# Earlier preparation of split weight blocks in the projection and linear stages, and a new distribution of the gathered context-expert rows over the projection's 44 blocks

A Trainium2 kernel in raw Bass, reviewed for correctness before it was run.

## The reference

~~~python
import math
import jax
import jax.numpy as jnp
from jax import lax
import numpy as np
D_MODEL = 1024
BATCH = 1
SEQ = 512
DEPTH = 2
GRID_W = 64
CTX_LEN = 256
EPS = 1e-6
RET_HEADS = 8
RET_DV = D_MODEL // RET_HEADS
RET_DK = RET_DV // 2
RET_CHUNK = 128
ROPE_BASE = 10000.0
CONF_WIDTH = D_MODEL // 2
CONF_TAPS = 31
HY_WIDTH = D_MODEL // 2
HY_ORDER = 2
HY_SHORT_TAPS = 3
HY_BANDS = 16
HY_EMB = 2 * HY_BANDS + 1
HY_HIDDEN = 64
HY_DECAY_SHORT_PCT = 0.3
HY_DECAY_LONG_PCT = 1.5
HY_DECAY_TARGET = 1e-2
PEER_HEADS = 8
PEER_NKEYS = 128
PEER_EXPERTS = PEER_NKEYS * PEER_NKEYS
PEER_DKEY = D_MODEL // PEER_HEADS
PEER_TOPK = 16
PEER_TOKEN_BLOCK = 128
N_BRANCH = 3
OFF_Q = 0
OFF_K = OFF_Q + RET_HEADS * RET_DK
OFF_V = OFF_K + RET_HEADS * RET_DK
OFF_G = OFF_V + RET_HEADS * RET_DV
OFF_CONF = OFF_G + RET_HEADS * RET_DV
OFF_HY = OFF_CONF + 2 * CONF_WIDTH
OFF_GATE = OFF_HY + (HY_ORDER + 1) * HY_WIDTH
IN_COLS = OFF_GATE + N_BRANCH * D_MODEL
kernel_name = "hybrid_retention_conformer_hyena_peer_dit"
def rms_norm(x, gain):
    xf = x.astype(jnp.float32)
    y = xf * lax.rsqrt(jnp.mean(xf * xf, axis=-1, keepdims=True) + EPS)
    return (y * gain.astype(jnp.float32)).astype(x.dtype)
def modulate(h, shift, scale):
    return h * (1 + scale) + shift
def adaln(cvec, w, b):
    m = (jax.nn.silu(cvec) @ w + b)[:, None, :]
    return jnp.split(m, 6, axis=-1)
def depthwise_conv(x, w, b):
    taps = w.shape[0]
    left = (taps - 1) // 2
    y = lax.conv_general_dilated(
        x, w[:, None, :].astype(x.dtype), window_strides=(1,),
        padding=[(left, taps - 1 - left)],
        dimension_numbers=('NWC', 'WIO', 'NWC'),
        feature_group_count=x.shape[-1])
    return y + b.astype(x.dtype)
def split_heads(a, d):
    return a.astype(jnp.float32).reshape(a.shape[0], a.shape[1], -1, d)
def grid_rope_angles(rows):
    rr, cc = jnp.meshgrid(jnp.arange(rows, dtype=jnp.float32),
                          jnp.arange(GRID_W, dtype=jnp.float32), indexing='ij')
    row = rr.reshape(-1)
    col = cc.reshape(-1)
    n_freq = RET_DK // 4
    inv = ROPE_BASE ** (-jnp.arange(n_freq, dtype=jnp.float32) / n_freq)
    ang = jnp.concatenate([row[:, None] * inv, col[:, None] * inv], axis=-1)
    return jnp.cos(ang), jnp.sin(ang)
def apply_rope(x, cos, sin):
    xp = x.reshape(x.shape[:-1] + (-1, 2))
    x0, x1 = xp[..., 0], xp[..., 1]
    c = cos[None, :, None, :]
    s = sin[None, :, None, :]
    return jnp.stack([x0 * c - x1 * s, x0 * s + x1 * c], axis=-1).reshape(x.shape)
def retention_chunkwise(q, k, v, log_g, s0):
    B, L, H, dk = q.shape
    dv = v.shape[-1]
    C = RET_CHUNK
    n = L // C
    qc = q.reshape(B, n, C, H, dk)
    kc = k.reshape(B, n, C, H, dk)
    vc = v.reshape(B, n, C, H, dv)
    idx = jnp.arange(C, dtype=jnp.float32)
    diff = idx[:, None] - idx[None, :]
    dmask = jnp.where(diff[None] >= 0,
                      jnp.exp(jnp.maximum(diff, 0.0)[None] * log_g[:, None, None]), 0.0)
    scores = jnp.einsum('bnihd,bnjhd->bnhij', qc, kc) * dmask
    intra = jnp.einsum('bnhij,bnjhe->bnihe', scores, vc)
    k_dec = kc * jnp.exp((C - 1 - idx)[:, None] * log_g[None, :])[:, :, None]
    chunk_kv = jnp.einsum('bnjhd,bnjhe->nbhde', k_dec, vc)
    g_chunk = jnp.exp(C * log_g)[None, :, None, None]
    def step(s, kv):
        return g_chunk * s + kv, s
    _, s_before = lax.scan(step, s0, chunk_kv)
    q_dec = qc * jnp.exp((idx + 1)[:, None] * log_g[None, :])[:, :, None]
    cross = jnp.einsum('bnihd,nbhde->bnihe', q_dec, s_before)
    return (intra + cross).reshape(B, L, H, dv)
def retention_final_states(k, v, log_g):
    L = k.shape[1]
    t = jnp.arange(L, dtype=jnp.float32)
    wf = jnp.exp((L - 1 - t)[:, None] * log_g[0][None, :])
    wb = jnp.exp(t[:, None] * log_g[1][None, :])
    s_f = jnp.einsum('blhd,lh,blhe->bhde', k, wf, v)
    s_b = jnp.einsum('blhd,lh,blhe->bhde', k, wb, v)
    return s_f, s_b
def bidir_retention(q, k, v, log_g, s0_f, s0_b):
    o_f = retention_chunkwise(q, k, v, log_g[0], s0_f)
    fl = lambda a: jnp.flip(a, axis=1)
    o_b = fl(retention_chunkwise(fl(q), fl(k), fl(v), log_g[1], s0_b))
    return o_f + o_b
def retention_branch(q, k, v, g, s0_f, s0_b, lp):
    o = bidir_retention(q, k, v, lp['log_g'], s0_f, s0_b)
    mu = jnp.mean(o, axis=-1, keepdims=True)
    var = jnp.mean(jnp.square(o - mu), axis=-1, keepdims=True)
    o = (o - mu) * lax.rsqrt(var + EPS)
    o = o.reshape(o.shape[0], o.shape[1], -1) * lp['ret_gn_g'].astype(jnp.float32)
    return (o.astype(g.dtype) * jax.nn.silu(g)) @ lp['w_br_ret']
def conformer_branch(pc, lp):
    a, b = jnp.split(pc, 2, axis=-1)
    h = depthwise_conv(a * jax.nn.sigmoid(b), lp['conf_dw_w'], lp['conf_dw_b'])
    hf = h.astype(jnp.float32)
    mu = jnp.mean(hf, axis=-1, keepdims=True)
    var = jnp.mean(jnp.square(hf - mu), axis=-1, keepdims=True)
    hn = (hf - mu) * lax.rsqrt(var + EPS) * lp['conf_ln_g'].astype(jnp.float32) + lp['conf_ln_b'].astype(jnp.float32)
    return jax.nn.silu(hn).astype(pc.dtype) @ lp['w_br_conf']
def hyena_filters(L, lp):
    f32 = jnp.float32
    t = jnp.arange(L, dtype=f32)
    t_norm = t / max(L - 1, 1)
    w_ang = 2.0 * math.pi * t / L
    bands = jnp.linspace(1e-4, HY_BANDS - 1, HY_BANDS, dtype=f32)
    feat = jnp.concatenate([t_norm[:, None], jnp.cos(w_ang[:, None] * bands),
                            -jnp.sin(w_ang[:, None] * bands)], axis=-1)
    freq = lp['hy_freq'].astype(f32)
    h = jnp.sin(freq * (feat @ lp['hy_w1'].astype(f32) + lp['hy_b1'].astype(f32)))
    h = jnp.sin(freq * (h @ lp['hy_w2'].astype(f32) + lp['hy_b2'].astype(f32)))
    h = (h @ lp['hy_w3'].astype(f32) + lp['hy_b3'].astype(f32)).reshape(L, HY_ORDER, 2, HY_WIDTH)
    deltas = jnp.abs(jnp.linspace(math.log(HY_DECAY_TARGET) / HY_DECAY_LONG_PCT,
                                  math.log(HY_DECAY_TARGET) / HY_DECAY_SHORT_PCT, HY_WIDTH, dtype=f32))
    window = jnp.exp(-t_norm[:, None] * deltas[None, :])
    h = h * window[:, None, None, :]
    h_fwd = h[:, :, 0]
    h_bwd = h[:, :, 1]
    taps = jnp.concatenate([h_fwd, jnp.zeros_like(h_fwd[:1]), jnp.flip(h_bwd[1:], axis=0)], axis=0)
    taps = taps * lax.rsqrt(jnp.sum(taps * taps, axis=0, keepdims=True) + EPS)
    return jnp.fft.rfft(taps, axis=0)
def hyena_branch(ph, filt_fft, lp):
    L = ph.shape[1]
    ph = depthwise_conv(ph, lp['hy_short_w'], lp['hy_short_b'])
    v, x1, x2 = jnp.split(ph, 3, axis=-1)
    z = v.astype(jnp.float32)
    bias = lp['hy_bias'].astype(jnp.float32)
    for o, gate in enumerate((x1, x2)):
        zf = jnp.fft.rfft(z, n=2 * L, axis=1)
        y = jnp.fft.irfft(zf * filt_fft[None, :, o, :], n=2 * L, axis=1)[:, :L]
        z = gate.astype(jnp.float32) * (y + z * bias[o])
    return z.astype(ph.dtype) @ lp['w_br_hy']
def mixer_block(p, s0_f, s0_b, rope, filt_fft, lp):
    q = split_heads(p[..., OFF_Q:OFF_K], RET_DK)
    k = split_heads(p[..., OFF_K:OFF_V], RET_DK) * RET_DK ** -0.5
    v = split_heads(p[..., OFF_V:OFF_G], RET_DV)
    if rope is not None:
        q = apply_rope(q, rope[0], rope[1])
        k = apply_rope(k, rope[0], rope[1])
    b_ret = retention_branch(q, k, v, p[..., OFF_G:OFF_CONF], s0_f, s0_b, lp)
    b_conf = conformer_branch(p[..., OFF_CONF:OFF_HY], lp)
    b_hy = hyena_branch(p[..., OFF_HY:OFF_GATE], filt_fft, lp)
    g_ret, g_conf, g_hy = jnp.split(jax.nn.sigmoid(p[..., OFF_GATE:]), N_BRANCH, axis=-1)
    return (g_ret * b_ret + g_conf * b_conf + g_hy * b_hy) @ lp['w_out']
def peer_ffn(h, w_q, sub_keys, u_tab, v_tab):
    B, L, D = h.shape
    T = B * L
    ht = h.reshape(T, D)
    q = (ht @ w_q).astype(jnp.float32).reshape(T, PEER_HEADS, 2, PEER_DKEY // 2)
    s = jnp.einsum('thpd,hpkd->thpk', q, sub_keys.astype(jnp.float32))
    s_top, i_top = lax.top_k(s, PEER_TOPK)
    cand_s = s_top[:, :, 0, :, None] + s_top[:, :, 1, None, :]
    cand_i = i_top[:, :, 0, :, None] * PEER_NKEYS + i_top[:, :, 1, None, :]
    best_s, best_j = lax.top_k(cand_s.reshape(T, PEER_HEADS, -1), PEER_TOPK)
    experts = jnp.take_along_axis(cand_i.reshape(T, PEER_HEADS, -1), best_j, axis=-1)
    gates = jax.nn.softmax(best_s, axis=-1)
    n_blk = T // PEER_TOKEN_BLOCK
    def expert_block(args):
        hb, eb, gb = args
        a = jnp.einsum('tkd,td->tk', u_tab[eb], hb)
        w = (jax.nn.gelu(a.astype(jnp.float32)) * gb).astype(hb.dtype)
        return jnp.einsum('tk,tkd->td', w, v_tab[eb])
    out = lax.map(expert_block, (ht.reshape(n_blk, PEER_TOKEN_BLOCK, D),
                                 experts.reshape(n_blk, PEER_TOKEN_BLOCK, -1),
                                 gates.reshape(n_blk, PEER_TOKEN_BLOCK, -1)))
    return out.reshape(B, L, D)
def setup_inputs(seed: int = 0) -> dict:
    key = jax.random.key(seed)
    ks = iter(jax.random.split(key, 40))
    def nrm(shape, scale):
        return jax.random.normal(next(ks), shape, jnp.float32) * scale
    D = D_MODEL
    hh = np.arange(RET_HEADS, dtype=np.float64)
    gamma0 = 1.0 - 2.0 ** (-5.0 - hh)
    base_logit = jnp.asarray(np.log(gamma0) - np.log1p(-gamma0), dtype=jnp.float32)
    return {
        'x': nrm((BATCH, SEQ, D), 1.0),
        'c': nrm((BATCH, D), 1.0),
        'ctx': nrm((BATCH, CTX_LEN, D), 1.0),
        'c_ctx': nrm((D,), 1.0),
        'ada_w': nrm((DEPTH, D, 6 * D), 0.5 * D ** -0.5),
        'ada_b': nrm((DEPTH, 6 * D), 0.02),
        'norm1_g': 1.0 + nrm((DEPTH, D), 0.02),
        'norm2_g': 1.0 + nrm((DEPTH, D), 0.02),
        'w_in': nrm((DEPTH, D, IN_COLS), D ** -0.5),
        'ret_decay_logit': base_logit + nrm((DEPTH, 2, RET_HEADS), 0.05),
        'ret_gn_g': 1.0 + nrm((DEPTH, RET_HEADS * RET_DV), 0.02),
        'w_br_ret': nrm((DEPTH, RET_HEADS * RET_DV, D), (RET_HEADS * RET_DV) ** -0.5),
        'conf_dw_w': nrm((DEPTH, CONF_TAPS, CONF_WIDTH), CONF_TAPS ** -0.5),
        'conf_dw_b': nrm((DEPTH, CONF_WIDTH), 0.02),
        'conf_ln_g': 1.0 + nrm((DEPTH, CONF_WIDTH), 0.02),
        'conf_ln_b': nrm((DEPTH, CONF_WIDTH), 0.02),
        'w_br_conf': nrm((DEPTH, CONF_WIDTH, D), CONF_WIDTH ** -0.5),
        'hy_short_w': nrm((DEPTH, HY_SHORT_TAPS, (HY_ORDER + 1) * HY_WIDTH), HY_SHORT_TAPS ** -0.5),
        'hy_short_b': nrm((DEPTH, (HY_ORDER + 1) * HY_WIDTH), 0.02),
        'hy_w1': nrm((DEPTH, HY_EMB, HY_HIDDEN), HY_EMB ** -0.5),
        'hy_b1': nrm((DEPTH, HY_HIDDEN), 0.02),
        'hy_freq': 1.0 + nrm((DEPTH, HY_HIDDEN), 0.1),
        'hy_w2': nrm((DEPTH, HY_HIDDEN, HY_HIDDEN), HY_HIDDEN ** -0.5),
        'hy_b2': nrm((DEPTH, HY_HIDDEN), 0.02),
        'hy_w3': nrm((DEPTH, HY_HIDDEN, 2 * HY_ORDER * HY_WIDTH), HY_HIDDEN ** -0.5),
        'hy_b3': nrm((DEPTH, 2 * HY_ORDER * HY_WIDTH), 0.02),
        'hy_bias': nrm((DEPTH, HY_ORDER, HY_WIDTH), 0.5),
        'w_br_hy': nrm((DEPTH, HY_WIDTH, D), HY_WIDTH ** -0.5),
        'w_out': nrm((DEPTH, D, D), D ** -0.5),
        'peer_wq': nrm((DEPTH, D, PEER_HEADS * PEER_DKEY), D ** -0.5),
        'peer_keys': nrm((DEPTH, PEER_HEADS, 2, PEER_NKEYS, PEER_DKEY // 2), (PEER_DKEY // 2) ** -0.5),
        'peer_u': nrm((DEPTH, PEER_EXPERTS, D), D ** -0.5),
        'peer_v': nrm((DEPTH, PEER_EXPERTS, D), 1.0),
        'final_g': 1.0 + nrm((D,), 0.02),
    }
def reference(x, c, ctx, c_ctx, ada_w, ada_b, norm1_g, norm2_g, w_in, ret_decay_logit, ret_gn_g,
              w_br_ret, conf_dw_w, conf_dw_b, conf_ln_g, conf_ln_b, w_br_conf, hy_short_w, hy_short_b,
              hy_w1, hy_b1, hy_freq, hy_w2, hy_b2, hy_w3, hy_b3, hy_bias, w_br_hy, w_out, peer_wq,
              peer_keys, peer_u, peer_v, final_g):
    L = x.shape[1]
    Lc = ctx.shape[1]
    ROWS = L // GRID_W
    rope = grid_rope_angles(ROWS)
    for l in range(DEPTH):
        last = l == DEPTH - 1
        lp = {
            'log_g': jax.nn.log_sigmoid(ret_decay_logit[l].astype(jnp.float32)),
            'ret_gn_g': ret_gn_g[l], 'w_br_ret': w_br_ret[l],
            'conf_dw_w': conf_dw_w[l], 'conf_dw_b': conf_dw_b[l],
            'conf_ln_g': conf_ln_g[l], 'conf_ln_b': conf_ln_b[l], 'w_br_conf': w_br_conf[l],
            'hy_short_w': hy_short_w[l], 'hy_short_b': hy_short_b[l],
            'hy_w1': hy_w1[l], 'hy_b1': hy_b1[l], 'hy_freq': hy_freq[l],
            'hy_w2': hy_w2[l], 'hy_b2': hy_b2[l], 'hy_w3': hy_w3[l], 'hy_b3': hy_b3[l],
            'hy_bias': hy_bias[l], 'w_br_hy': w_br_hy[l], 'w_out': w_out[l],
        }
        mod = adaln(c, ada_w[l], ada_b[l])
        mod_c = adaln(c_ctx[None, :], ada_w[l], ada_b[l])
        u_c = modulate(rms_norm(ctx, norm1_g[l]), mod_c[0], mod_c[1])
        if last:
            pk_c = u_c @ w_in[l][:, OFF_K:OFF_V]
            pv_c = u_c @ w_in[l][:, OFF_V:OFF_G]
        else:
            p_c = u_c @ w_in[l]
            pk_c = p_c[..., OFF_K:OFF_V]
            pv_c = p_c[..., OFF_V:OFF_G]
        s_f, s_b = retention_final_states(split_heads(pk_c, RET_DK) * RET_DK ** -0.5,
                                          split_heads(pv_c, RET_DV), lp['log_g'])
        u = modulate(rms_norm(x, norm1_g[l]), mod[0], mod[1])
        p = u @ w_in[l]
        x = x + mod[2] * mixer_block(p, s_f, s_b, rope, hyena_filters(L, lp), lp)
        x = x + mod[5] * peer_ffn(modulate(rms_norm(x, norm2_g[l]), mod[3], mod[4]),
                                  peer_wq[l], peer_keys[l], peer_u[l], peer_v[l])
        if not last:
            zero = jnp.zeros_like(s_f)
            ctx = ctx + mod_c[2] * mixer_block(p_c, zero, zero, None, hyena_filters(Lc, lp), lp)
            ctx = ctx + mod_c[5] * peer_ffn(modulate(rms_norm(ctx, norm2_g[l]), mod_c[3], mod_c[4]),
                                            peer_wq[l], peer_keys[l], peer_u[l], peer_v[l])
    return rms_norm(x, final_g)
_drawn_inputs = setup_inputs
def setup_inputs(seed=0):
    import zlib
    import numpy as np
    out = dict(_drawn_inputs(seed))
    spreads = {}
    factors = {'ret_gn_g': 3.674,
     'conf_dw_b': 2.823,
     'conf_ln_g': 3.759,
     'conf_ln_b': 3.597,
     'final_g': 2.863}
    for name, (base, spread) in spreads.items():
        noise = np.random.default_rng([zlib.crc32(name.encode()), seed]).standard_normal(out[name].shape)
        drawn = base * np.exp(spread * noise) if base else spread * noise
        out[name] = jnp.asarray(drawn.astype(out[name].dtype))
    for name, factor in factors.items():
        out[name] = (out[name] * factor).astype(out[name].dtype)
    return out
~~~

## The kernel before

This version passed the check below.

Parts that the change does not touch are left out, as marked.

~~~python
import math
from contextlib import ExitStack
import numpy as np
import concourse.bass as bass
from concourse import mybir
F32 = mybir.dt.float32
U32 = mybir.dt.uint32
F32R = mybir.dt.float32r
BF16 = mybir.dt.bfloat16
ALU = mybir.AluOpType
ACT = mybir.ActivationFunctionType
AX = mybir.AxisListType
ds = bass.ds
P = 128
D = 1024
KC = D // P
SEQ, CTX = 512, 256
DEPTH = 2
EPS = 1e-6
GRID_W = 64
HEADS, DK, DV = 8, 64, 128
TAPS, HALF = 31, 15
CW = HW = 512
CT4 = CW // P
EMB, HID = 33, 64
NK = 128
TOPK = 16
NMIX, NQ = 92, 8
LOW = -3.0e38
# ... lines 30 to 35 left out
NPAR = _at
class Count:
    def __init__(self, nc, stack, name):
        self.sem = stack.enter_context(nc.semaphore(name))
# ... lines 40 to 44 left out
def build(nc, xT, cT, ctxT, final_g, ada, mix, peer_u, peer_uv, peer_rows, peer_v, par, hw1, hw2, hw3, keys, k_mats, k_rope,
          k_dec, k_decc, k_feat_x, k_feat_c, k_win_x, k_win_c, k_dft_x, k_dft_c, out):
    stack = ExitStack()
    with stack:
        M0 = -(-(14208 + NPAR + 265) // 8) * 8
        kept = stack.enter_context(nc.sbuf_tensor("kept", [P, M0], F32))
        sb_at = nc.sbuf_base - 4 * M0
        arena = stack.enter_context(nc.sbuf_tensor("arena", [P, 53200 - M0], F32))
        ps = stack.enter_context(nc.psum_tensor("psum", [P, 8, 512], F32))
        spec_d = nc.dram_tensor("spec_scratch", (2, 2, P, 4 * 2 * 512), F32, kind="Internal").ap()
        gate_d = nc.dram_tensor("gate_scratch", (NK, P, SEQ), F32, kind="Internal").ap()
        ctx_rows_d = nc.dram_tensor("ctx_rows_scratch", (2, P, D), F32, kind="Internal").ap()
        ctx_ids_d = nc.dram_tensor("ctx_ids_scratch", (2, P, P), U32, kind="Internal").ap()
        ctx_gates_d = nc.dram_tensor("ctx_gates_scratch", (2, P, P), F32, kind="Internal").ap()
# ... lines 59 to 106 left out
        T_OF = {"X": SEQ, "C": CTX}
# ... lines 108 to 125 left out
        SEG = {"X": 0, "C": 1}
# ... lines 127 to 191 left out
        def act_round(act, x, hi):
            for kc in range(x.shape[1]):
                act.activation(hi[:, kc, :], x[:, kc, :], ACT.Copy).then_inc(act_a.sem, 1)
        def dve_rest(dve, x, hi, lo, n):
            for kc in range(x.shape[1]):
                dve.wait_ge(act_a.sem, act_a.at(n + kc + 1))
                last = dve.tensor_tensor(lo[:, kc, :], x[:, kc, :], hi[:, kc, :].bitcast(F32), ALU.subtract)
            last.then_inc(dve_a.sem, 1)
        def act_round_block(act, hi2, j, n, k):
            act.wait_ge(loaded[k % 4].sem, loaded[k % 4].at(4 * j + (16 * (k // 4) + 16)))
            act.wait_ge(blocks_done.sem, blocks_done.at(j + (k - 1)))
            act.activation(hi2[:, k % 2, :], ring[:, k % 4, :], ACT.Copy).then_inc(block_hi.sem, 1)
        def dve_rest_block(dve, hi2, n, k):
            dve.wait_ge(block_hi.sem, block_hi.at(n + (k + 1)))
            dve.tensor_tensor(ring_lo[:, k % 4, :], ring[:, k % 4, :], hi2[:, k % 2, :].bitcast(F32), ALU.subtract)\
               .then_inc(block_lo.sem, 1)
        def skewed(eng, n, prepare, finish, begun, more, unrolled=False):
            if not begun:
                prepare(0, 0)
            if unrolled:
                for i in range(n // 4 - 1):
                    for k in range(4):
                        prepare(4 * i, k + 1)
                        finish(i, k)
            elif n > 4:
                with eng.Fori(0, n // 4 - 1) as i:
                    for k in range(4):
                        prepare(4 * i, k + 1)
                        finish(i, k)
            for k in range(4):
                if k < 3 or more:
                    prepare(n - 4, k + 1)
                finish(n // 4 - 1, k)
        def skewed_after_norm(n, prepare, finish):
            for j in range(n):
                if 2 < j + 1 < n:
                    prepare(4 * ((j + 1) // 4), (j + 1) % 4)
                finish(j // 4, j % 4)
        def pe_split_block(pe, hi2, first, n0, j, k, x, T):
            pe.wait_ge(block_lo.sem, block_lo.at(j + (n0 + k + 1)))
            pe.wait_ge(bank_free.sem, bank_free.at(j + (first + k + 1)))
            for kc in range(KC):
                c = slice(kc * P, (kc + 1) * P)
                last = pe_products(pe, ps[:, k, 0:T], (hi2[:, k % 2, c], ring_lo[:, k, c]),
                                   (x[0][:, kc, :], x[1][:, kc, :]), kc == 0, kc == KC - 1)
            last.then_inc(blocks_done.sem, 1)
        def pe_split_linear(pe, hi2, first, n0, n, x, T):
            with pe.Fori(0, n // 4) as i:
                for k in range(4):
                    pe_split_block(pe, hi2, first, n0, 4 * i, k, x, T)
        def pe_linear_after_norm(pe, hi2, n, x, T):
            for j in range(2, n):
                pe_split_block(pe, hi2, 0, 0, 4 * (j // 4), j % 4, x, T)
        ctx_weight = area(M0 + 38312, P)
        ctx_id = area(M0 + 38160, P).bitcast(U32)
        ctx_gate = area(M0 + 38032, P)
        ctx_h = area(M0 + 37008, D)
        ctx_out = area(8192, D)
        def gather_ctx(pool, table, bufs, first, end, freed=0):
            for q in range(end - first):
                if q >= len(bufs):
                    pool.wait_ge(ctx_free.sem, ctx_free.at(freed + q - len(bufs) + 1))
                pool.indirect_dma_start(bufs[q % len(bufs)], None, table,
                                        bass.IndirectOffsetOnAxis(ap=ctx_id[:, first + q:first + q + 1], axis=0))\
                    .then_inc(ctx_rows_in[q % len(bufs)].sem, 16)
        def rows_landed(dve, bufs, start, q, before):
            k = (q - start) % len(bufs)
            turns = (q - start) // len(bufs) + 1 + len(range(k, start, len(before or bufs)))
            dve.wait_ge(ctx_rows_in[k].sem, ctx_rows_in[k].at(16 * turns))
# ... lines 261 to 265 left out
        def ctx_adds(dve, bufs, start, first, end, before=None):
            for q in range(first, end):
                x = rows_landed(dve, bufs, start, q, before)
                dve.drain()
                dve.scalar_tensor_tensor(ctx_out, x, ctx_weight[:, q:q + 1], ctx_out, ALU.mult, ALU.add).then_inc(ctx_free.sem, 1)
        def shares(total, parts, first=0):
            at = [first + total * n // parts for n in range(parts + 1)]
            return list(zip(at, at[1:]))
# ... lines 274 to 283 left out
        def load_filter_features(sp, s):
            T = T_OF[s]
# ... lines 286 to 328 left out
        def pe_ada_columns(pe, x):
            for c in range(3):
                pe.wait_ge(rows_out.sem, rows_out.at(x + (c + 1)))
                for k in range(4):
                    last = pe.matmul(ada_columns[:, ds(8 * x + (8 * c + 2 * k), 2)],
                                     ada_rows[0:2, c, k * P:(k + 1) * P], ident[0:2, 0:2], start=True, stop=True)
                last.then_inc(columns_done.sem, 1)
        def pe_ada(pe, x):
# ... lines 337 to 416 left out
        def stage_filters(l, s):
            L = T_OF[s]
# ... lines 419 to 440 left out
            MAGIC, TWO_PI = 12582912.0, 2.0 * math.pi
            HI = float(np.float32(6.28125))
            LO = TWO_PI - HI
            with nc.Block() as block:
# ... lines 445 to 454 left out
                def _(pe):
# ... lines 456 to 461 left out
                    pe.wait_ge(filter_in[0].sem, filter_in[0].at(ready))
                    pe.matmul(ps[0:HID, 4, 0:L], w1[0:EMB, :], feat[0:EMB, :], start=True, stop=True).then_inc(pe_a.sem, 1)
                    pe.wait_ge(act_a.sem, act_a.at(1))
                    pe.matmul(ps[0:HID, 5, 0:L], w2[0:HID, :], h1[0:HID, :], start=True, stop=True).then_inc(pe_a.sem, 1)
                    pe.wait_ge(act_a.sem, act_a.at(2))
                    for n in range(nt):
                        for q in range(4):
# ... lines 469 to 471 left out
                            pe.matmul(ps[:, q, :], h2[0:HID + 1, n * P:(n + 1) * P], w3[0:HID + 1, q * 512:(q + 1) * 512],
                                      start=True, stop=True).then_inc(pe_a.sem, 1)
                        if n > 0:
                            energies(n - 1)
# ... lines 476 to 507 left out
                def _(dve):
# ... lines 509 to 546 left out
                    for o in range(2):
                        for kt in range(ne):
                            for r in range(2):
# ... lines 550 to 557 left out
                                j += 1
            if not (l == 0 and s == "C"):
                filter_in[0].add(ready)
            for c in filter_in[1:]:
# ... lines 562 to 572 left out
        def stage_norm(s, norm, dst, rs):
            T = T_OF[s]
# ... lines 575 to 606 left out
        def stage_norm_split(s, norm, dst, rs, x, split):
            T = T_OF[s]
# ... lines 609 to 666 left out
        def places(s):
            T = T_OF[s]
# ... lines 669 to 676 left out
            m["g"] = area(b + 12288, 8 * T)
            m["cp"] = area(b + 16384, 4, T + 2 * HALF)
            m["hc"] = area(b + 18552, 4, T)
            m["hp"] = area(b + 20600, 12, T + 2)
            m["hp_flat"] = flat(b + 20600, 6168)
            m["rest"] = r = b + 26768
            m["ret"] = b + 18552
            m["project_split"] = (split_tensor("pu_hi" + s, r, KC, T), split_tensor("pu_lo" + s, r + 4096, KC, T),
                                  split_tensor("p_ring_hi" + s, r + 8192, 2, 1024))
            m["merge_split"] = (split_tensor("mu_hi" + s, b + 8192, KC, T), split_tensor("mu_lo" + s, b + 12288, KC, T),
                                split_tensor("m_ring_hi" + s, b + 16384, 2, 1024))
            m["branch_split"] = (split_tensor("hc_hi" + s, r + 2048, 4, T), split_tensor("hc_lo" + s, b + 20600, 4, T),
                                 split_tensor("z_hi" + s, r + 4096, 4, T), split_tensor("z_lo" + s, b + 22648, 4, T))
            return m
        both = {s: places(s) for s in ("C", "X")}
        r = both["X"]["rest"]
        late_ctx = dict(both["C"], u=area(r, 8, CTX), qk=area(r + 8192, 8 * CTX), rest=r + 10240, v=area(M0 + 18552, 2, 1024),
                        project_split=(split_tensor("pu_hi_late", r + 2048, KC, CTX), split_tensor("pu_lo_late", r + 4096, KC, CTX),
                                       split_tensor("p_ring_hi_late", r + 6144, 2, 1024)))
        def stage_project(s, m, full, beside=None):
            T, nt = m["T"], m["nt"]
            n_qk = 8 if full else 4
            total = 44 if full else 12
            off = 0 if full else 4
            tmp = area(m["ret"], 4, T)
            qk, v, g = m["qk"], m["v"], m["g"]
            u_hi, u_lo, hi2 = m["project_split"]
            head_sum = lt[:, 3:5, 0:nt]
            bufs = [area(M0 + 20600 + 1024 * k, D) for k in range(6)]
            late = [area(m["ret"] + 1024 * k, D) for k in range(2)]
            if beside == "adds":
                late = [area(6144, D), area(7168, D)] + late
            table = peer_v if beside == "adds" else peer_rows
            LATE = 30 if beside == "adds" else 14
            EARLY = P - LATE
            parts_of = shares(24, 8) + shares(40, 8, 24) + shares(24, 8, 64) + shares(EARLY - 88, 8, 88) + shares(LATE, 12, EARLY)
            with nc.Block() as block:
                @block.sync
                def _(sp):
                    if beside:
                        sp.dma_start(ctx_id, ctx_ids_d[1]).then_inc(ctx_in.sem, 16)
                        if beside == "adds":
                            sp.dma_start(ctx_gate, ctx_gates_d[1]).then_inc(ctx_in.sem, 16)
                        else:
                            sp.dma_start(ctx_h, ctx_rows_d[1]).then_inc(ctx_in.sem, 16)
                    load_ahead(sp, total)
                if beside:
                    @block.gpsimd
                    def _(pool):
                        pool.wait_ge(ctx_in.sem, ctx_in.at(32))
                        gather_ctx(pool, table, bufs, 0, EARLY)
                        pool.wait_ge(bank_free.sem, bank_free.at(32 + (5 if beside == "adds" else 4)))
                        gather_ctx(pool, table, late, EARLY, P, EARLY)
                @block.tensor
                def _(pe):
                    pe_linear_after_norm(pe, hi2, n_qk, (u_hi, u_lo), T)
                    with pe.Fori(0, 2) as i:
                        for k in range(4):
                            pe.wait_ge(loaded[k].sem, loaded[k].at(16 * i + (4 * n_qk + 16)))
                            pe.wait_ge(bank_free.sem, bank_free.at(4 * i + (n_qk + k + 1)))
                            for tt in range(nt):
                                for kc in range(KC):
                                    last = pe.matmul(ps[:, k, tt * P:(tt + 1) * P], m["u"][:, kc, tt * P:(tt + 1) * P],
                                                     ring[:, k, kc * P:(kc + 1) * P], start=kc == 0, stop=kc == KC - 1)
                            last.then_inc(blocks_done.sem, 1)
                    if full:
                        pe_split_linear(pe, hi2, 16, 8, 28, (u_hi, u_lo), T)
                @block.scalar
                def _(act):
                    def rounder(first, n0):
                        return lambda j, k: act_round_block(act, hi2, j + first, n0, k)
                    def sigmoid(first):
                        def finish(i, k):
                            act.wait_ge(blocks_done.sem, blocks_done.at(4 * i + (first + k + 1)))
                            act.wait_ge(bank_free.sem, bank_free.at(4 * i + (first + k + 1)))
                            act.activation(tmp[:, k, :], ps[:, k, 0:T], ACT.Sigmoid).then_inc(gate_ready.sem, 1)
                        return finish
                    def nothing(i, k):
                        pass
                    if beside == "adds":
                        act.activation(ctx_weight, ctx_weight, ACT.Gelu_apprx_tanh).then_inc(ctx_gelu.sem, 1)
                    skewed_after_norm(n_qk, rounder(0, 0), nothing)
                    if full:
                        skewed(act, 8, rounder(16, 8), sigmoid(16), False, True)
                        glu = sigmoid(24)
                        skewed(act, 8, rounder(24, 16), lambda i, k: glu(i, k) if k % 2 else None, True, True)
                        skewed(act, 12, rounder(32, 24), nothing, True, False)
                @block.vector
                def _(dve):
                    def rest(n0):
                        return lambda j, k: dve_rest_block(dve, hi2, j + n0, k)
                    def keep_qk(i, k):
                        dve.wait_ge(blocks_done.sem, blocks_done.at(4 * i + (k + 1)))
                        dve.tensor_copy(qk[:, ds(4 * T * i + (off + k) * T, T)], ps[:, k, 0:T]).then_inc(bank_free.sem, 1)
                    def keep_v(i, k):
                        dve.wait_ge(blocks_done.sem, blocks_done.at(4 * i + (n_qk + k + 1)))
                        x = ps[:, k, 0:T].rearrange("p (a b) -> p a b", b=P)
                        dve.tensor_reduce(head_sum[:, k % 2], x, AX.X, ALU.add)
                        dve.drain()
                        dve.scalar_tensor_tensor(v[:, :, ds(4 * P * i + k * P, P)], head_sum[:, k % 2].unsqueeze(2).broadcast_to([P, nt, P]),
                                                 -1.0 / DV, x, ALU.mult, ALU.add).then_inc(bank_free.sem, 1)
                    def keep_g(i, k):
                        dve.wait_ge(gate_ready.sem, gate_ready.at(4 * i + (k + 1)))
                        dve.tensor_tensor(g[:, ds(4 * T * i + k * T, T)], ps[:, k, 0:T], tmp[:, k, :], ALU.mult)\
                           .then_inc(bank_free.sem, 1)
                    cp_flat = m["cp"].rearrange("p a b -> p (a b)")
                    cstep = T + 2 * HALF
                    def keep_glu(i, k):
                        if k % 2:
                            dve.wait_ge(gate_ready.sem, gate_ready.at(2 * i + (8 + (k + 1) // 2)))
                            dve.tensor_tensor(cp_flat[:, ds(2 * cstep * i + (k // 2) * cstep + HALF, T)],
                                              ps[:, k - 1, 0:T], tmp[:, k, :], ALU.mult).then_inc(bank_free.sem, 2)
                    hp_flat = m["hp"].rearrange("p a b -> p (a b)")
                    hstep = T + 2
                    def with_ctx(keep, first):
                        def finish(i, k):
                            keep(i, k)
                            at, end = parts_of[first + 4 * i + k]
                            work = ctx_adds if beside == "adds" else ctx_dots
                            if first < 32:
                                work(dve, bufs, 0, at, end)
                            else:
                                work(dve, late, EARLY, at, end, bufs)
                        return finish if beside else keep
                    def keep_hp(i, k):
                        dve.wait_ge(blocks_done.sem, blocks_done.at(4 * i + (32 + k + 1)))
                        dve.tensor_copy(hp_flat[:, ds(4 * hstep * i + k * hstep + 1, T)], ps[:, k, 0:T]).then_inc(bank_free.sem, 1)
                    if beside:
                        dve.wait_ge(ctx_in.sem, ctx_in.at(32))
                    if beside == "adds":
                        dve.memset(ctx_out, 0.0)
                        dve.wait_ge(ctx_gelu.sem, ctx_gelu.at(1))
                        dve.tensor_tensor(ctx_weight, ctx_weight, ctx_gate, ALU.mult)
                        dve.drain()
                    skewed_after_norm(n_qk, rest(0), with_ctx(keep_qk, 0))
                    if beside:
                        for n in range(8):
                            with_ctx(keep_v, 8)(n // 4, n % 4)
                    else:
                        with dve.Fori(0, 2) as i:
                            for k in range(4):
                                keep_v(i, k)
                    if full:
                        dve.memset(m["cp"][:, :, 0:HALF], 0.0)
                        dve.memset(m["cp"][:, :, HALF + T:], 0.0)
                        skewed(dve, 8, rest(8), with_ctx(keep_g, 16), False, True, beside)
                        skewed(dve, 8, rest(16), with_ctx(keep_glu, 24), True, True, beside)
                        dve.drain()
                        dve.memset(m["hp"][:, :, 0:1], 0.0)
                        dve.memset(m["hp"][:, :, T + 1:], 0.0)
                        skewed(dve, 12, rest(24), with_ctx(keep_hp, 32), True, False, beside)
                    if s == "C":
                        dve.drain()
                        dve.tensor_copy(ctx_k, qk[:, 4 * T:8 * T].rearrange("p (a b) -> p a b", b=T))
                        dve.tensor_copy(ctx_v, v)
            if full:
                gate_ready.add(12)
            if beside:
                ctx_in.add(32)
                counted_ctx(bufs, EARLY)
                counted_ctx(late, LATE)
            if beside == "adds":
                ctx_gelu.add(1)
            block_hi.add(total - 8)
            block_lo.add(total - 8)
            streamed(total, total)
        def stage_rope(m):
            a = m["rest"]
            cos, sin, t = area(a, 512), area(a + 512, 512), area(a + 1024, 2, 512)
            qk = m["qk"]
            with nc.Block() as block:
                @block.sync
                def _(sp):
                    sp.dma_start(cos, k_rope[0]).then_inc(consts_in.sem, 16)
                    sp.dma_start(sin, k_rope[1]).then_inc(consts_in.sem, 16)
                @block.tensor
                def _(pe):
                    for n in range(8):
                        if n >= 2:
                            pe.wait_ge(dve_a.sem, dve_a.at(n - 1))
                        pe.matmul(ps[:, n % 2, :], rotate, qk[:, n * 512:(n + 1) * 512], start=True, stop=True)\
                          .then_inc(pe_a.sem, 1)
                @block.vector
# ... lines 860 to 871 left out
        def stage_retention(s, m):
            T, nt = m["T"], m["nt"]
            tiles = [("own", j) for j in range(nt)] + ([("ctx", j) for j in range(2)] if s == "X" else [])
            NJ = len(tiles)
            PAIRS = HEADS // 2
            SCORE, OUT, VAR, SPREAD = (0, 1, 2, 3), (4, 5), 6, 7
            a = m["rest"]
            lag, decc = area(a, 896), area(a + 896, 2, 640)
            a += 2176
# ... lines 881 to 892 left out
            SC = DK ** -0.5
            gn = par_of("gn")
            if s == "X":
                EXPONENTS, COMPLETE, ROOT = {1: (0, 1)}, {3: (0,), 4: (1,)}, (2, 5)
                SPREADS, NORMS = {j: (j - 2,) for j in range(2, 6)}, {j: (j - 3,) for j in range(3, 6)}
            else:
                EXPONENTS, COMPLETE, ROOT = {0: (0, 1)}, {1: (0, 1)}, (3, 0)
                SPREADS, NORMS = {1: (0, 1, 2, 3)}, {}
            late_norms = [n for n in range(4) if not any(n in x for x in NORMS.values())]
            def gated_of(head):
                return g[:, T * head:T * head + T]
            with nc.Block() as block:
# ... lines 905 to 958 left out
                def _(pe):
                    def score(i):
# ... lines 961 to 964 left out
                        for h in range(2):
# ... lines 966 to 968 left out
                            else:
                                k = ctx_k[rows, c, jt * P:jt * P + P]
                            pe.matmul(ps[:, SCORE[2 * (i % 2) + h], 0:T], k, qk[rows, c * T:c * T + T], start=True, stop=True)\
                              .then_inc(score_ready.sem, 1)
                    def values(i):
# ... lines 974 to 992 left out
                    def spread(n, row):
# ... lines 994 to 999 left out
                        pe.matmul(ps[:, bank, 0:T], ones[32 * row:32 * row + 1, :], rs[32 * row:32 * row + 1, :],
                                  start=True, stop=True).then_inc(spread_ready.sem, 1)
                    score(0)
                    score(1)
# ... lines 1004 to 1100 left out
        def stage_conformer(s, m):
            T = m["T"]
            a = m["rest"]
            hs = area(a, 12, T)
            tmp, sq, rs = area(a + 6144, 4, T), area(a + 8192, 4, T), area(a + 10240, T)
# ... lines 1106 to 1216 left out
        def stage_hyena(s, m):
            T, nt = m["T"], m["nt"]
            ne, K2 = nt // 2, T // 2
            a = m["rest"]
            hs = area(a, 12, T)
            sums = [area(a + 6144 + 1024 * ne * odd, ne, 2, 512) for odd in range(2)]
# ... lines 1223 to 1234 left out
            with nc.Block() as block:
# ... lines 1236 to 1319 left out
                def _(dve):
                    def combine(u, k):
# ... lines 1322 to 1349 left out
                        elif u == 1:
                            last.then_inc(spectrum_read.sem, 1)
                    def finish(u):
                        o = u // 2
                        for c in range(2):
# ... lines 1355 to 1362 left out
                    for u in range(4):
                        combine(u, 0)
                        if u > 0:
                            finish(u - 1)
                        if ne > 1:
                            combine(u, 1)
                    finish(3)
            consts_in.add(16)
            gates_in[0].add(16 * ne)
# ... lines 1372 to 1381 left out
        def stage_merge_others(s, m):
            T = m["T"]
            z = area(m["rest"], 12, T)[:, 0:4, :]
            tmp = area(m["rest"] + 6144, 4, T)
            part = area(m["rest"] + 8192, 4, T)
            mg = m["merged"].rearrange("p a t -> p (a t)")
            u_hi, u_lo, hi2 = m["merge_split"]
# ... lines 1389 to 1465 left out
        def stage_linear(s, x, split, evacuate, after_norm=False):
            T = T_OF[s]
            x_hi, x_lo, hi2 = split
            with nc.Block() as block:
# ... lines 1470 to 1480 left out
                def _(act):
                    if after_norm:
                        skewed_after_norm(8, lambda j, k: act_round_block(act, hi2, j, 0, k), lambda i, k: None)
                        return
                    act_round(act, x, x_hi)
                    skewed(act, 8, lambda j, k: act_round_block(act, hi2, j, 0, k), lambda i, k: None, False, False)
                @block.vector
                def _(dve):
# ... lines 1489 to 1491 left out
                    if after_norm:
                        skewed_after_norm(8, lambda j, k: dve_rest_block(dve, hi2, j, k), keep)
                        return
                    dve_rest(dve, x, x_hi, x_lo, 0)
                    skewed(dve, 8, lambda j, k: dve_rest_block(dve, hi2, j, k), keep, False, False)
            if not after_norm:
                act_a.add(KC)
                dve_a.add(1)
# ... lines 1500 to 1503 left out
        def stage_out(s, m):
            T = T_OF[s]
# ... lines 1506 to 1510 left out
        def mixer(l, s):
            m = both[s]
            beside = None if s == "C" else "dots" if l < DEPTH - 1 else "adds"
            stage_norm_split(s, 0, m["u"], area(M0 + 8192, T_OF[s]), area(M0 + 8704, KC, T_OF[s]), m["project_split"])
            stage_project(s, m, True, beside)
            if beside == "adds":
                stage_merge_ctx()
                stage_norm_split("C", 0, late_ctx["u"], area(late_ctx["rest"], CTX), area(M0 + 18552, KC, CTX),
                                 late_ctx["project_split"])
                stage_project("C", late_ctx, False)
            if s == "X":
                stage_rope(m)
# ... lines 1523 to 1527 left out
        TOK = SEQ + CTX
# ... lines 1529 to 1533 left out
        DENSE = 3
        TD = DENSE * P
        HALVED = 1
        TD_OF = [TD if l != HALVED else TD - P // 2 for l in range(DEPTH)]
# ... lines 1538 to 1548 left out
        def stage_select(l, s, with_ada):
            T = T_OF[s]
# ... lines 1551 to 1553 left out
            CHUNKS = 32
# ... lines 1555 to 1567 left out
            PAIRS = 7 * TOPK
# ... lines 1569 to 1584 left out
            with nc.Block() as block:
# ... lines 1586 to 1615 left out
                def _(pe):
                    def scores(n, half):
# ... lines 1618 to 1620 left out
                        for h in range(4 * half, 4 * half + 4):
                            last = pe.matmul(ps[:, 2 + (h % 4) // 2, (h % 2) * 256:(h % 2) * 256 + 256], q3[:, h, P * t:P * t + P],
                                             keys_sb[:, h, :], start=True, stop=True)
                        last.then_inc(pe_a.sem, 1)
                    def turn(t):
# ... lines 1626 to 1629 left out
                    def gates(t, n):
# ... lines 1631 to 1634 left out
                        for q in range(4):
                            last = pe.matmul(ps[:, n % 2, q * P:(q + 1) * P], hot_j[n % 3][:, q, :], hot_i[n % 3][:, q, :],
                                             start=True, stop=True)
                        last.then_inc(pe_b.sem, 1)
                    pe.wait_ge(consts_in.sem, consts_in.at(16))
# ... lines 1640 to 1918 left out
        def stage_split(l):
            two = l != HALVED
            T = TD_OF[l]
            twice = area(M0 + 4096, KC, 2, P // 2)
            with nc.Block() as block:
# ... lines 1924 to 1933 left out
                def _(act):
                    for kc in range(KC):
                        act.activation(h_hi[:, kc, T % P:T], ht["X"][:, kc, 0:T - T % P], ACT.Copy).then_inc(act_a.sem, 1)
                    if not two:
                        act.activation(h_hi[:, :, 0:T % P], ht["X"][:, :, T - T % P:T], ACT.Copy).then_inc(act_a.sem, 1)
                    for half in range(2):
                        act.wait_ge(gate_stored[half].sem, gate_stored[half].at(0))
                    act.wait_ge(pe_a.sem, pe_a.at(1))
                    act.activation(h_rows[0], ps[:, 0:2, :].rearrange("p a b -> p (a b)"), ACT.Copy)
                    if not two:
                        act.wait_ge(pe_a.sem, pe_a.at(2))
                        act.activation(h_rows[1], ps[:, 2:4, :].rearrange("p a b -> p (a b)"), ACT.Copy)
                @block.tensor
                def _(pe):
                    for kc in range(KC):
                        last = pe.transpose(ps[:, kc // 4, (kc % 4) * P:(kc % 4 + 1) * P], ht["X"][:, kc, TD:SEQ], ident)
                    last.then_inc(pe_a.sem, 1)
                    if not two:
                        pe.wait_ge(dve_a.sem, dve_a.at(1))
                        for kc in range(KC):
# ... lines 1954 to 1957 left out
                def _(dve):
                    for half in range(2):
                        dve.wait_ge(gate_stored[half].sem, gate_stored[half].at(0))
                    if not two:
                        for r in range(2):
                            last = dve.tensor_copy(twice[:, :, r, :], ht["X"][:, :, T:TD])
# ... lines 1964 to 1974 left out
                    for kc in range(KC):
                        dve.wait_ge(act_a.sem, act_a.at(kc + 1))
                        dve.tensor_tensor(h_lo[:, kc, T % P:T], ht["X"][:, kc, 0:T - T % P], h_hi[:, kc, T % P:T].bitcast(F32), ALU.subtract)
                    if not two:
                        dve.wait_ge(act_a.sem, act_a.at(KC + 1))
                        dve.tensor_tensor(h_lo[:, :, 0:T % P], ht["X"][:, :, T - T % P:T], h_hi[:, :, 0:T % P].bitcast(F32), ALU.subtract)
            act_a.add(KC if two else KC + 1)
            pe_a.add(1 if two else 2)
            if not two:
                dve_a.add(1)
            if two:
                ctx_in.add(48)
        def stage_experts(l):
            halved = l == HALVED
            T = TD_OF[l]
            NBUF = 6 if halved else 4
            PER = 4
# ... lines 1992 to 2006 left out
            def at_most(b, k, n):
                return not isinstance(b, int) or b + k < n
            def past(b, k, n):
                return not isinstance(b, int) or b + k >= n
            with nc.Block() as block:
                @block.sync
# ... lines 2013 to 2051 left out
                def _(pe):
# ... lines 2053 to 2061 left out
                    def outputs(b, k, end):
                        pe.wait_ge(v_split.sem, v_split.at(b + (k + 1)))
                        pe.wait_ge(w_ready.sem, w_ready.at(b + (k + 1)))
                        for q in range(T // P):
                            first = T % P + q * P
                            for half in range(2):
                                c = slice(half * 512, half * 512 + 512)
                                last = pe_products(pe, ps[:, 2 * q + half, :], (w_parts[:, k % 2, first:first + P], w_parts[:, k % 2, TD + first:TD + first + P]),
                                                   (v_ring_hi[:, k % 2, c], ring_lo[:, 2 + k % 2, c]), False, end)
                        if halved:
                            for half in range(2):
                                c = slice(half * 512, half * 512 + 512)
                                pe.matmul(ps[0:P // 2, 4 + half, :], w_parts[:, k % 2, 0:P // 2], ring_lo[:, 2 + k % 2, c],
                                          start=False, stop=False)
                                last = pe.matmul(ps[:, 4 + half, :], w_parts[:, k % 2, TD - P // 2:TD + P // 2], v_ring_hi[:, k % 2, c],
                                                 start=False, stop=end)
                        last.then_inc(o_done.sem, 1)
                    def step(b, k, at):
# ... lines 2080 to 2082 left out
                    for bank in range(2 * DENSE):
                        pe.matmul(ps[:, bank, :], zeros[:, 0:P], zeros, start=True, stop=False)
                    hidden(0, 0)
                    hidden(0, 1)
# ... lines 2087 to 2194 left out
        def stage_merge_experts(l):
# ... lines 2196 to 2198 left out
            with nc.Block() as block:
# ... lines 2200 to 2211 left out
                def _(pe):
                    pe.wait_ge(act_a.sem, act_a.at(DENSE))
                    for n, (s, tiles) in enumerate(parts):
                        for kc in range(KC):
# ... lines 2216 to 2218 left out
                            for t, x in enumerate(tiles):
                                if l == HALVED and t == 2:
                                    for half, y in enumerate((x, o_rows[1])):
                                        at = t * P + half * (P // 2)
                                        pe.matmul(ps[:, kc, at:at + P // 2], y[:, c], fold, start=True, stop=True)
                                else:
                                    last = pe.transpose(ps[:, kc, t * P:(t + 1) * P], x[:, c], ident)
# ... lines 2226 to 2252 left out
        def choose(l, s):
            stage_norm_split(s, 1, ht[s], area(small, T_OF[s]), area(M0 + 16384, KC, T_OF[s]), query_split[s])
            def keep(dve, i, k):
                T = T_OF[s]
                return dve.tensor_copy(qp[:, ds(4 * T * i + k * T, T)], ps[:, k, 0:T])
            stage_linear(s, ht[s], query_split[s], keep, True)
            stage_select(l, s, l < DEPTH - 1 and s == "X")
        def experts(l):
# ... lines 2261 to 2264 left out
        for l in range(DEPTH):
            last = l == DEPTH - 1
            stage_modulation(l)
            if not last:
                stage_filters(l, "C")
            stage_filters(l, "X")
            if not last:
                mixer(l, "C")
                choose(l, "C")
# ... lines 2274 to 2331 left out
def kernel(x, c, ctx, c_ctx, ada_w, ada_b, norm1_g, norm2_g, w_in, ret_decay_logit, ret_gn_g, w_br_ret, conf_dw_w,
# ... lines 2333 to 2336 left out
    A = np.asarray
# ... lines 2338 to 2383 left out
    args = {n: nc.dram_tensor("in_" + n, a.shape, mybir.dt.from_np(a.dtype), kind="ExternalInput").ap()
            for n, a in arrays.items()}
    out = nc.dram_tensor("out_0", (P, KC * SEQ), F32, kind="ExternalOutput").ap()
# ... lines 2387 to 2391 left out
~~~

## The change

The change lets the Vector engine compute the low part of weight block 3 before it evacuates block 0. When context-expert rows are handled beside the projection, it also computes the low part of block 16 before the last value block is evacuated, so that TensorE waits less. The row work is redistributed: none beside the first two blocks, a steady three rows per block through the gate and GLU blocks, and 29 late rows beside the last twelve blocks for both the dot and the add variant.

~~~diff
--- before.py
+++ after.py
@@ -221,11 +221,13 @@
             for k in range(4):
                 if k < 3 or more:
                     prepare(n - 4, k + 1)
                 finish(n // 4 - 1, k)
-        def skewed_after_norm(n, prepare, finish):
+        def skewed_after_norm(n, prepare, finish, begun=False):
+            if not begun:
+                prepare(0, 3)
             for j in range(n):
-                if 2 < j + 1 < n:
+                if 3 < j + 1 < n:
                     prepare(4 * ((j + 1) // 4), (j + 1) % 4)
                 finish(j // 4, j % 4)
         def pe_split_block(pe, hi2, first, n0, j, k, x, T):
             pe.wait_ge(block_lo.sem, block_lo.at(j + (n0 + k + 1)))
@@ -706,11 +708,11 @@
             late = [area(m["ret"] + 1024 * k, D) for k in range(2)]
             if beside == "adds":
                 late = [area(6144, D), area(7168, D)] + late
             table = peer_v if beside == "adds" else peer_rows
-            LATE = 30 if beside == "adds" else 14
+            LATE = 29
             EARLY = P - LATE
-            parts_of = shares(24, 8) + shares(40, 8, 24) + shares(24, 8, 64) + shares(EARLY - 88, 8, 88) + shares(LATE, 12, EARLY)
+            parts_of = 2 * [(0, 0)] + shares(18, 6) + shares(30, 6, 18) + [(48, 51), (51, 51)] + shares(48, 16, 51) + shares(LATE, 12, EARLY)
             with nc.Block() as block:
                 @block.sync
                 def _(sp):
                     if beside:
@@ -800,27 +802,30 @@
                         return finish if beside else keep
                     def keep_hp(i, k):
                         dve.wait_ge(blocks_done.sem, blocks_done.at(4 * i + (32 + k + 1)))
                         dve.tensor_copy(hp_flat[:, ds(4 * hstep * i + k * hstep + 1, T)], ps[:, k, 0:T]).then_inc(bank_free.sem, 1)
+                    rest(0)(0, 3)
                     if beside:
                         dve.wait_ge(ctx_in.sem, ctx_in.at(32))
                     if beside == "adds":
                         dve.memset(ctx_out, 0.0)
                         dve.wait_ge(ctx_gelu.sem, ctx_gelu.at(1))
                         dve.tensor_tensor(ctx_weight, ctx_weight, ctx_gate, ALU.mult)
                         dve.drain()
-                    skewed_after_norm(n_qk, rest(0), with_ctx(keep_qk, 0))
+                    skewed_after_norm(n_qk, rest(0), with_ctx(keep_qk, 0), True)
                     if beside:
                         for n in range(8):
+                            if n == 7:
+                                rest(8)(0, 0)
                             with_ctx(keep_v, 8)(n // 4, n % 4)
                     else:
                         with dve.Fori(0, 2) as i:
                             for k in range(4):
                                 keep_v(i, k)
                     if full:
                         dve.memset(m["cp"][:, :, 0:HALF], 0.0)
                         dve.memset(m["cp"][:, :, HALF + T:], 0.0)
-                        skewed(dve, 8, rest(8), with_ctx(keep_g, 16), False, True, beside)
+                        skewed(dve, 8, rest(8), with_ctx(keep_g, 16), bool(beside), True, beside)
                         skewed(dve, 8, rest(16), with_ctx(keep_glu, 24), True, True, beside)
                         dve.drain()
                         dve.memset(m["hp"][:, :, 0:1], 0.0)
                         dve.memset(m["hp"][:, :, T + 1:], 0.0)
~~~

## The check

The check is the build for the chip, then a run in the instruction-level simulator with its race detector on. The run must end, and the outputs must be finite and agree with the reference within bounds. The ways it can end:

A. it passes
B. a data race: two accesses to the same memory (SBUF, PSUM or DRAM) that nothing orders, a PSUM bank conflict among them
C. a semaphore race: a wait that different increments can meet, or an increment or clear that is not ordered with a wait and can change what the wait sees
D. deadlock or hang: instructions wait on each other for ever, whether the build finds the cycle, the simulator stops, or the run times out
E. NaN or inf turns up in an output or on the way
F. wrong values: finite, but they differ from the reference by more than the check allows
G. a read of memory that was never written or still holds another tile's data, or an access out of bounds
H. the build refuses the kernel: no space, an operand or instruction that the hardware rules do not allow, or a check of the builder such as low-precision accumulation
I. the chip stops the program with an error

## The review, before the run

**Block 3 prepared early.** On ScalarE the order is unchanged, because `finish` is `nothing`. Its rounding of block 3 waits `blocks_done` at 0 + (3 - 1) = 2. Blocks 0 and 1 are multiplied in the norm stage, since `pe_linear_after_norm` starts at 2, so `hi2[:, 1]` is free. VectorE then waits `block_hi` at 4 and writes `ring_lo` slot 3, which has no earlier reader in this stage. Nothing on that path needs `keep_qk(0)`, so there is no cycle. With `n_qk = 4` the loop prepares nothing more. Safe.

**Block 16 prepared early.** `rest(8)(0, 0)` waits `block_hi` at 9. ScalarE's rounding needs `loaded[0]` at 80 and `blocks_done` at 15. Value block 14 has already been evacuated when n = 7, so 15 is reached. `ring_lo` slot 0 was last read by block 4, and `keep_qk` has waited past that block. `begun` is `bool(beside)`, so the block is prepared exactly once on both paths, and `block_lo` still advances by total - 8. Safe.

**Shares.** The list has 2 + 6 + 6 + 2 + 16 + 12 = 44 entries. The ranges run 0–18, 18–48, 48–51, 51–99 and 99–128, with `EARLY` = 99. Every row is handled once, and all early rows are consumed before `hp`, which overlays `bufs`, is written. Empty shares remove no drain that a neighbouring operation needs, since the path without context rows runs the same operations.

**Row semaphores.** This is the place that deserves the least trust. `ctx_rows_in[k]` serves both early buffer k (row mod 6) and late buffer k. Within the early phase, Pool waits `ctx_free` before reusing a buffer, so each semaphore has one DMA in flight. Between the phases the only guard is `pool.wait_ge(bank_free.sem, bank_free.at(32 + (5 if beside == "adds" else 4)))`. The first two late gathers in the dots case have no `ctx_free` wait.

`bank_free` starts four ahead, because block b waits at b + 1. So 36 means 32 evacuations, which `keep_glu` reaches at block 31. In `with_ctx`, `keep(i, k)` runs before the row work, so the share of block 31 is still outstanding when Pool is released.

- Before, dots: `EARLY` = 114 and the block-31 share is rows 110–113, on semaphores 2, 3, 4 and 5. The late gathers use 0 and 1, whose last early rows 108 and 109 were consumed beside block 30. There is no overlap.
- After, dots: `shares(48, 16, 51)` ends with rows 96–98, on semaphores 0, 1 and 2. The first late rows, 99 and 100, also use semaphores 0 and 1.

VectorE waits for row 96 with `ctx_rows_in[0]` at 16 × 17 = 272. Row 96 was issued after only 91 rows had been freed, and nothing that Pool waits on shows that it landed. Row 99 can therefore be issued on the same semaphore while row 96 is in flight and before VectorE's wait has passed. Increments of either DMA can contribute to 272. Row 97 and row 100 have the same problem on semaphore 1.

The Trainium skill's "DMA: Bandwidth & Descriptors" says that two DMAs in flight on one semaphore can satisfy the earlier wait before the earlier data has landed, and that sharing a queue does not order completions. Both gathers coming from Pool does not close this.

**Adds.** Its guard is 37, the first `keep_hp`, which follows all early row work in VectorE order. Safe with `EARLY` = 99.

**Late buffers.** For dots they overlay `tmp`, whose last read is `keep_glu` of block 31. The memory is free at 36, so only the semaphore is unsafe. `counted_ctx` receives the new counts.

**Numerics and space.** The arithmetic is the same, and no new allocation or operand shape appears.

Chances: A 18%, B 6%, C 68%, D 3%, E 1%, F 2%, G 1%, H 1%, I 0%.

Forecast: C

## The result

The version failed with a semaphore race.

~~~text
SemaphoreRace: Pool (I-5874) increments semaphore 167:ctx_rows_loaded_0 from 272 to 288 and is not ordered after DVE (I-6908)'s wait for it >= 272, which can be met by Pool (I-5862) (incremented it to 272) and also by this update: on hardware the wait may pass after either.
~~~

## The repair

A later version passed the same check. Against the failing version:

~~~diff
--- before.py
+++ after.py
@@ -722,18 +722,19 @@
                         else:
                             sp.dma_start(ctx_h, ctx_rows_d[1]).then_inc(ctx_in.sem, 16)
                     load_ahead(sp, total)
                 if beside:
                     @block.gpsimd
                     def _(pool):
                         pool.wait_ge(ctx_in.sem, ctx_in.at(32))
                         gather_ctx(pool, table, bufs, 0, EARLY)
                         pool.wait_ge(bank_free.sem, bank_free.at(32 + (5 if beside == "adds" else 4)))
+                        pool.wait_ge(ctx_free.sem, ctx_free.at(EARLY))
                         gather_ctx(pool, table, late, EARLY, P, EARLY)
                 @block.tensor
                 def _(pe):
                     pe_linear_after_norm(pe, hi2, n_qk, (u_hi, u_lo), T)
                     with pe.Fori(0, 2) as i:
                         for k in range(4):
                             pe.wait_ge(loaded[k].sem, loaded[k].at(16 * i + (4 * n_qk + 16)))
                             pe.wait_ge(bank_free.sem, bank_free.at(4 * i + (n_qk + k + 1)))
                             for tt in range(nt):
~~~

## Why

**The fault.** `ctx_rows_in[k]` counts gathers into early buffer k and also into late buffer k, because `gather_ctx` increments `ctx_rows_in[q % len(bufs)].sem` in both phases. Within a phase, a buffer's next gather waits on `ctx_free`. Between the phases of the dots case, that wait is missing for the first two late rows: `if q >= len(bufs):` is false for q = 0 and 1. Beyond the waits that the early gathers have already passed in Pool's order, the last of them `ctx_free` at 93, their only guard is `pool.wait_ge(bank_free.sem, bank_free.at(32 + (5 if beside == "adds" else 4)))`, which is 36.

Block b waits for `bank_free` at b + 1, so the count stands four ahead of the evacuations. A value of 36 means 32 evacuations, reached by `keep_glu` of block 31. In `with_ctx`, `keep(i, k)` comes before `work(dve, bufs, 0, at, end)`. Pool is therefore released while the row share of block 31 is still to be done.

**The arithmetic.** With `LATE = 29`, `EARLY` is 99. `shares(48, 16, 51)` gives three rows to each of blocks 16 to 31, so block 31 has rows 96, 97 and 98, on semaphores 0, 1 and 2. Row 96 is the seventeenth early row on semaphore 0, and `rows_landed` waits there for 16 × 17 = 272. The first late row, 99, adds 16 to the same semaphore and takes it to 288. Nothing orders that increment after the wait. These are the numbers in the message: an increment "from 272 to 288" against a wait for ">= 272". Rows 97 and 100 meet on semaphore 1 in the same way, although the message names only semaphore 0.

**Why the earlier version passed.** There `LATE` was 14 in the dots case and `EARLY` was 114. Block 31 had rows 110 to 113, on semaphores 2 to 5. The late gathers started on 0 and 1, whose last early rows, 108 and 109, belonged to block 30. Those waits stood before the `keep_glu` that brings the count to 36. The guard held only because of the row numbers modulo 6, and the new split changed them.

**The repair.** The one added line is `pool.wait_ge(ctx_free.sem, ctx_free.at(EARLY))`. VectorE raises `ctx_free` once for each row it has used; the line is printed in `ctx_adds`, while the body of `ctx_dots` is left out. At 99, VectorE has passed every early wait on every row semaphore, so no late increment can precede one. This cures the ordering itself and does not depend on how the rows are shared. It makes no cycle: the early rows need only early gathers, and late rows are first used from block 32 on.

The earlier preparation of blocks 3 and 16 stays unchanged in the passing version, as do the new `parts_of` and `LATE = 29`. The preparation has nothing to do with the fault. `LATE` and `parts_of` exposed the weak guard and did not need to be undone. The adds case was already ordered by its 37, which needs `keep_hp` of block 32, after all early rows in VectorE's order.

**What is not settled.** The class `Count` is partly left out, so tying 272 to the dots pass assumes that the count starts at zero there. The numbers agree exactly with that. No run shows whether restoring `LATE = 14` together with the old shares for dots alone would pass (not run).

## On a chip

It could do harm on a chip: the Trainium skill's "DMA: Bandwidth & Descriptors" says that with two DMAs in flight on one semaphore, early completions of the later one can let a wait pass before the earlier data has landed, so VectorE could use an older row in the buffer of row 96 or 97. Row 96 is issued several rows before it is needed, so it may usually have landed; no chip run is shown.

## The review in hindsight

The review named both the cause and the letter. The deciding step was to see that "`keep(i, k)` runs before the row work, so the share of block 31 is still outstanding when Pool is released", and then to reduce the rows of that share modulo 6 for both splits. That gave rows 96 and 99 on semaphore 0 with a wait at 272, the value the tool reported.

Doing the same count on the old split, rows 110 to 113 on semaphores 2 to 5, explained why the unchanged guard had passed before. The review also kept the memory question (`tmp` is free at 36) apart from the semaphore question, which pointed away from B. Its clearance of the early preparation of blocks 3 and 16 agrees with the repaired version, which keeps both.

## What to carry to other kernels

When one semaphore per buffer slot serves two phases, check that the first increments of the second phase are ordered after the last waits of the first, or that their issuer has itself waited for the full count of the first phase's DMAs on that semaphore, and not merely that the new buffers' memory is free. A change to how work is split can break an unchanged guard, so recompute which items are outstanding when the guard opens and which semaphores they map to. A guard that counts a different event, such as a bank evacuation signalled before the item work, does not by itself show that the items were consumed; look for a wait on the consumer's own count that covers every item, or check that the counted event stands after the last item's work in the consumer's order.
